# A change to a kernel

A Trainium2 kernel in Tile. Each change is traced through the code before it is run; then its result is given, and at the end why.

## The inputs

From the reference program:

~~~python
D_MODEL = 1024
BATCH = 1
SEQ = 256
DEPTH = 2
CHUNK = 64
Q_BLOCK = 128
NORM_EPS = 1e-6
MLA_HEADS = 8
MLA_Q_LORA = 512
MLA_KV_LORA = 256
MLA_NOPE = 128
MLA_ROPE = 64
MLA_V = 128
MLA_WIDTH = MLA_HEADS * MLA_V
ROPE_BASE = 10000.0
RWKV_HEAD = 64
RWKV_HEADS = D_MODEL // RWKV_HEAD
RWKV_WIDTH = RWKV_HEADS * RWKV_HEAD
RWKV_DECAY_LORA = 64
RWKV_AAA_LORA = 64
RWKV_SHIFT_COLS = 3 * RWKV_WIDTH + RWKV_DECAY_LORA + RWKV_AAA_LORA
RWKV_GN_EPS = 64e-5
GLA_HEADS = 4
GLA_KEY_WIDTH = D_MODEL // 2
GLA_WIDTH = D_MODEL
GLA_DK = GLA_KEY_WIDTH // GLA_HEADS
GLA_DV = GLA_WIDTH // GLA_HEADS
GLA_GATE_LORA = 16
GLA_GATE_NORM = 16.0
IN_SIZES = (
    MLA_Q_LORA, MLA_KV_LORA, MLA_ROPE, MLA_WIDTH,
    RWKV_SHIFT_COLS, RWKV_WIDTH,
    GLA_KEY_WIDTH, GLA_KEY_WIDTH, GLA_WIDTH, GLA_GATE_LORA, GLA_WIDTH,
    D_MODEL, D_MODEL, D_MODEL,
)
N_IN = sum(IN_SIZES)
kernel_name = "hybrid_mla_rwkv7_gla_stream_block"
_first_inputs = setup_inputs
~~~

The reference program's inputs, by name, type and shape:

~~~text
x: float32 [1, 256, 1024]
c: float32 [1, 1024]
positions: int32 [1, 256]
ada_w: float32 [2, 1024, 3072]
ada_b: float32 [2, 3072]
norm_pre: float32 [2, 1024]
norm_post: float32 [2, 1024]
w_in: float32 [2, 1024, 12240]
rwkv_mu: float32 [2, 3200]
mla_q_norm: float32 [2, 512]
mla_kv_norm: float32 [2, 256]
mla_w_uq: float32 [2, 512, 1536]
mla_w_ukv: float32 [2, 256, 2048]
mla_w_o: float32 [2, 1024, 1024]
rwkv_w0: float32 [2, 1024]
rwkv_w2: float32 [2, 64, 1024]
rwkv_a0: float32 [2, 1024]
rwkv_a2: float32 [2, 64, 1024]
rwkv_k_k: float32 [2, 1024]
rwkv_k_a: float32 [2, 1024]
rwkv_r_k: float32 [2, 16, 64]
rwkv_ln_w: float32 [2, 1024]
rwkv_ln_b: float32 [2, 1024]
rwkv_w_o: float32 [2, 1024, 1024]
gla_w2: float32 [2, 16, 512]
gla_b: float32 [2, 512]
gla_norm: float32 [2, 256]
gla_w_o: float32 [2, 1024, 1024]
w_out: float32 [2, 1024, 1024]
~~~

## The kernel

This version passes the check below. Parts that the changes do not touch are left out, as marked.

~~~python
import math
from contextlib import ExitStack
import numpy as np
import concourse.bass as bass
import concourse.tile as tile
from concourse import mybir
from concourse._compat import with_exitstack
F32 = mybir.dt.float32
BF16 = mybir.dt.bfloat16
F32R = mybir.dt.float32r
I32 = mybir.dt.int32
AF = mybir.ActivationFunctionType
ALU = mybir.AluOpType
AX = mybir.AxisListType
PSUM = bass.MemoryType.PSUM
DRAM = bass.MemoryType.DRAM
P = 128
T = 256
D = 1024
KD = 8
# ... lines 21 to 25 left out
GLA_SCALE = 128 ** -0.5
# ... lines 27 to 33 left out
S_GQ, S_GK, S_GV, S_GZ, S_GATE_C = 7, 9, 11, 15, 19
S_CQ, S_CKV, S_MZ, S_GATE_A, S_RZ, S_GATE_B = 29, 31, 32, 36, 40, 44
# ... lines 36 to 42 left out
CHUNK = 1024
# ... lines 44 to 55 left out
        hi = Fraction(round(f * 4096), 4096)
# ... lines 57 to 77 left out
):
    nc = tc.nc
    V, A, G, PE = nc.vector, nc.scalar, nc.gpsimd, nc.tensor
# ... lines 81 to 86 stand in the diff
    ps_m = ctx.enter_context(tc.tile_pool(name="ps_m", bufs=3, space=PSUM))
    xsrc = [x.rearrange("(i p) d -> i p d", p=P), dram.tile([2, P, D], F32, tag="x1", name="x1", bufs=1)]
# ... lines 89 to 103 left out
    ident = cut(P)
    gmask = cut(128)
    amask = cut(P)
    halfsel = cut(2)
    sgn = cut(1)
    one_b = cut(1)
    ifreq = cut(1)
    eps6 = cut(1)
    gneps = cut(1)
# ... lines 113 to 115 left out
    def sums(ps, src, sel):
        for half in range(2):
            PE.matmul(ps[:, half], src[:, half * P:(half + 1) * P], sel, start=True, stop=True)
    def to_rows(pool, src, n, nm):
        hl = pool.tile([P, 2, 2, n], F32R, tag=f"hl{n}", name=f"hl{nm}", bufs=2)
        V.tensor_copy(hl[:, :, 0], src)
        V.tensor_sub(hl[:, :, 1], src, hl[:, :, 0].bitcast(F32))
        ps = ps_m.tile([2 * n, T], F32, tag="m", name=f"ptr{nm}")
        for half in range(2):
            PE.matmul(
                ps[:, half * P:(half + 1) * P], hl[:, half].rearrange("p a b -> p (a b)").bitcast(F32), ident,
                start=True, stop=True)
        rows = pool.tile([2 * n, T], F32R, tag=f"rows{n}", name=f"rows{nm}", bufs=2)
        A.copy(rows, ps)
        return rows
    def spread(ps, rows, j, sel):
# ... lines 132 to 137 stand in the diff
        with tc.tile_pool(name="rope", bufs=1, reuse_waits="tile") as rp:
            posi = rp.tile([P, T], I32, name="posi")
# ... lines 140 to 179 left out
        L = Layer()
        L.par = const.tile([P, NPAR], F32, tag="par", name=f"par{l}", bufs=2)
        nc.sync.dma_start(L.par, par[l])
        L.mod = const.tile([P, 24], F32, tag="mod", name=f"mod{l}", bufs=2)
        L.der = const.tile([P, 25 + 8 + 8 + 8], F32, tag="der", name=f"der{l}", bufs=2)
        L.s1 = const.tile([P, 8], F32, tag="s1", name=f"s1_{l}", bufs=2)
        L.gcol = const.tile([P, 8], F32, tag="gcol", name=f"gcol{l}", bufs=2)
        L.p = lambda n, i=0, w=1: L.par[:, POFF[n] + i:POFF[n] + i + w]
        return L
    def derive(L):
        mu0 = POFF["mu_l"]
        G.tensor_scalar(L.der[:, 0:25], L.par[:, mu0:mu0 + 25], -1.0, 1.0, ALU.mult, ALU.add)
        G.tensor_scalar(L.der[:, 25:41], L.par[:, POFF["w0"]:POFF["w0"] + 16], 0.5, None, ALU.mult)
        G.tensor_scalar(L.der[:, 41:49], L.p("k_a", 0, 8), -1.0, 1.0, ALU.mult, ALU.add)
        L.omm = lambda n, i: L.der[:, POFF[n] - mu0 + i:POFF[n] - mu0 + i + 1]
# ... lines 195 to 200 stand in the diff
    since = [0]
    def interleave():
# ... lines 203 to 206 left out
    def ada_part(L, l, slots, pool=None):
# ... lines 208 to 218 left out
    def start(L, hl, firsts, order):
        hhi, hlo = hl
# ... lines 221 to 224 left out
        xn = pp.tile([P, KD, T], F32, name="xn0")
# ... lines 226 to 228 left out
        for n, src, pool, tag in firsts:
# ... lines 230 to 234 left out
        ss = ps_m.tile([P, T], F32, tag="m", name="ss0")
        for s in range(4):
            sq = pp.tile([P, 2, T], F32, tag="sq", name="sq0", bufs=2)
# ... lines 238 to 241 left out
        A.activation(ri, ss, AF.Sqrt, scale=1.0 / D, bias=eps6)
        V.reciprocal(ri, ri)
        for s in range(4):
            x2 = xn[:, 2 * s:2 * s + 2]
            V.tensor_mul(x2, x2, ri.unsqueeze(1).broadcast_to([P, 2, T]))
# ... lines 247 to 253 stand in the diff
            if what == "a":
                k = len(ks)
# ... lines 256 to 261 left out
            else:
                n, src = firsts[len(slots)][:2]
                w = pp.tile([P, 2, CHUNK], F32, name=f"w_{n}")
                for i in range(2):
                    nc.sync.dma_start(w[:, i], src[:, i * CHUNK:(i + 1) * CHUNK])
                early[n] = banks[len(slots)]
                slots.append((w, early[n]))
# ... lines 269 to 275 stand in the diff
        V.tensor_add(L.mod[:, sc], L.mod[:, sc], L.p("ada_b", 8 + k0, k1 - k0))
        V.scalar_tensor_tensor(L.s1[:, sh], L.mod[:, sc], 1.0, L.p("norm_pre", k0, k1 - k0), ALU.add, ALU.mult)
# ... lines 278 to 280 left out
    def weights(src, name, n=2048, pool=None, sub=None):
# ... lines 282 to 285 left out
                hi, lo = [wts.tile([P, CHUNK], F32R, tag=t, name=f"{t}_{name}", bufs=4) for t in ("hi", "lo")]
            else:
                hi, lo = [pool.tile([P, CHUNK], F32R, name=f"{t}{c}_{name}") for t in ("hi", "lo")]
# ... lines 289 to 294 left out
    def dense(ps, w, kt, i, act):
        ah, al = act
        at = i * kt * P
        hi, lo = w[at // CHUNK]
# ... lines 299 to 319 stand in the diff
    def dense_pair(src, name, act, **how):
        if name in early:
            return early.pop(name)
        w = weights(src, name, **how)
        ps = ps_d.tile([P, 2, T], F32, tag="d", name=f"ps_{name}")
# ... lines 325 to 327 left out
    def split(hi, lo, src, scale=None):
        if scale is None:
            A.copy(hi, src)
            V.tensor_sub(lo, src, hi.bitcast(F32))
        else:
            A.activation(hi, src, AF.Copy, scale=scale)
            V.scalar_tensor_tensor(lo, src, scale, hi.bitcast(F32), ALU.mult, ALU.subtract)
# ... lines 335 to 337 left out
        A.activation(r, r, AF.Sqrt, scale=inv, bias=eps6)
        V.reciprocal(r, r)
        rows = to_rows(pool, r, 1, nm)
        ps = ps_m.tile([P, T], F32, tag="m", name=f"ri{nm}")
        spread(ps, rows, 0, pick1)
        return ps
    def norm_rows(pp, parts, nm):
# ... lines 345 to 349 left out
        A.activation(sm[:, 2:3], sm[:, 2:3], AF.Sqrt, scale=1.0 / D, bias=eps6)
        V.reciprocal(sm[:, 2:3], sm[:, 2:3])
        return sm[:, 2:3]
# ... lines 353 to 364 stand in the diff
    def prenorm(L, hl, pp, xr, i):
        hhi, hlo = hl
# ... lines 367 to 369 left out
        for half in range(2):
# ... lines 371 to 373 left out
            hT = pp.tile([P, 4, P], F32, tag="hT", name="hT", bufs=2)
            for pr in range(2):
                for k in (2 * pr, 2 * pr + 1):
                    kk = half * 4 + k
                    if k % 2:
                        A.activation(hT[:, k], ps[:, k], AF.Identity, scale=L.s1[:, kk:kk + 1], bias=L.mod[:, kk:kk + 1])
# ... lines 380 to 386 stand in the diff
    def rw_prep(L, l, qp, h, sh):
        R = Layer()
        R.vs = rw.tile([P, 4, T], F32, tag="vs", name=f"vs{l}{qp}", bufs=2)
        R.AR = rw.tile([P, 4, 8, 2, 32], F32, tag="AR", name=f"AR{l}{qp}")
        R.BK = rw.tile([P, 4, 8, 2, 32], F32, tag="BK", name=f"BK{l}{qp}")
        R.GC = rw.tile([P, 4, 8], F32, tag="GC", name=f"GC{l}{qp}")
# ... lines 393 to 399 stand in the diff
            ks = rp.tile([P, 4, T], F32, name="ks")
            k2 = rp.tile([P, 4, T], F32, name="k2")
            rs = rp.tile([P, 4, T], F32, name="rs")
            G.memset(E1[:, :, :, 0:1], 1.0)
            for s in range(2):
# ... lines 405 to 423 left out
                    cum.rearrange("p g (c t) -> p (g c) t", t=32), AF.Exp)
                A.activation(E2[:, g2], cum, AF.Exp, scale=-1.0)
# ... lines 426 to 434 stand in the diff
                    g = 2 * s + i
                    j = qp * 4 + g
# ... lines 437 to 461 stand in the diff
                V.tensor_mul(k2[:, g2], k2[:, g2], bc)
                G.tensor_mul(av[:, g2], av[:, g2], k2[:, g2])
# ... lines 464 to 466 left out
                ar = R.AR[:, g2].rearrange("p g c s t -> p (g c) s t")
                bk = R.BK[:, g2].rearrange("p g c s t -> p (g c) s t")
                V.scalar_tensor_tensor(ar[:, :, s], v3(k2[:, g2]), -1.0, e1[:, :, 0:32], ALU.mult, ALU.mult)
# ... lines 470 to 480 stand in the diff
    def rw_chain(L, l, qp, R, orw, rc):
        n = f"{l}{qp}"
        Gm = rc.tile([P, 8, 2, 2, 64], F32, name="Gm")
        for c4 in range(2):
# ... lines 485 to 501 left out
        for g2 in range(2):
# ... lines 503 to 507 left out
        Bb = rc.tile([P, 32, 32], F32, tag="s4", name="Bb", bufs=2)
        for pr in range(2):
# ... lines 510 to 512 left out
        Xb = rc.tile([P, 16, 32], F32, tag="s4", name="Xb", bufs=2)
        G.memset(Xb, 0.0)
        for pr in range(2):
# ... lines 516 to 527 left out
        Xs = rc.tile([P, 8, 2, 32], F32, name="Xs")
        for pr in range(2):
# ... lines 530 to 532 left out
        Y = rc.tile([P, 8, 2, 64], F32, tag="s4", name="Y", bufs=2)
        STs = [rc.tile([P, 4, 2, 64], F32, name=f"ST{i}") for i in range(2)]
        vals = [rc.tile([P, 2, 2, 2, 64], F32, name=f"vals{i}") for i in range(2)]
        for t in STs + vals:
            G.memset(t, 0.0)
        ST = None
        def rows(g2, x):
            return slice(64 * g2 + 32 * x, 64 * g2 + 32 * x + 32)
        def chan(qi):
            return slice(64 * qi, 64 * qi + 64)
        pairs = [(g2, gh) for g2 in range(2) for gh in range(2)]
        def by_token(ch):
            pt = ps_c.tile([P, 3, P], F32, tag="c", name="ptok")
            tk = None
            bks = rc.tile([P, 3 * P], F32, tag="bks", name="bks", bufs=1)
            bk, bv = bks[:, 0:2 * P], bks[:, 2 * P:3 * P]
            G.tensor_copy(bv.rearrange("p (g t) -> p g t", g=4), R.vs[:, :, 32 * ch:32 * ch + 32])
            PE.transpose(pt[:, 2], bv, ident)
            if ch < 7:
                G.tensor_mul(
                    bk.rearrange("p (g t) -> p g t", g=4), R.BK[:, :, ch].rearrange("p g s t -> p g (s t)"),
                    R.GC[:, :, ch:ch + 1].broadcast_to([P, 4, 64]))
                for gh in range(2):
                    PE.transpose(pt[:, gh], bk[:, gh * P:(gh + 1) * P], ident)
                tk = rc.tile([P, 2, P], F32, tag="tok", name="tok", bufs=2)
            for g2, gh in pairs:
                g = 2 * gh + g2
                A.copy(
                    vals[ch % 2][rows(g2, 1 - gh), :, gh, g2],
                    pt[32 * g:32 * g + 32, 2].rearrange("p (q v) -> p q v", q=2))
            if tk is not None:
# ... lines 564 to 674 stand in the diff
            else:
                V.scalar_tensor_tensor(tg, tg, 1.0, po, ALU.add, ALU.mult)
                (V if b == 2 and s == 3 else G).tensor_add(m, m, tg)
    def gla_gates(L, l, krgl, gp):
# ... lines 679 to 685 stand in the diff
            pg = ps_m.tile([P, 2, T], F32, tag="m", name="pg")
            for i in range(2):
                hd = 2 * s + i
# ... lines 689 to 691 left out
        A.activation(ab, ab, AF.Exp, scale=-1.0)
        A.activation(ab, ab, AF.Ln, bias=one_b)
        G.tensor_sub(mn, mn, ab)
        cum = big("cum")
        for hd in range(4):
            V.tensor_tensor_scan(cum[:, hd], m64, mn[:, hd], 0.0, ALU.mult, ALU.add)
        e1, e2, ke = big("e1"), big("e2"), big("ke")
        c4 = cum.rearrange("p h (c t) -> p (h c) t", t=64)
        A.activation(e1, cum, AF.Exp, scale=1.0 / 16)
        A.activation(e2, cum, AF.Exp, scale=-1.0 / 16)
        G.tensor_sub(
            ke.rearrange("p h (c t) -> p (h c) t", t=64),
            c4[:, :, 63:64].broadcast_to([P, 16, 64]), c4)
        A.activation(ke, ke, AF.Exp, scale=1.0 / 16)
# ... lines 706 to 712 stand in the diff
            return gp.tile([P, 2, T], F32, tag="g2", name=name, bufs=3)
        e1, e2, ke, el = gates
        qd = big("qd")
# ... lines 716 to 727 stand in the diff
        ks, qs = far[:, 0], far[:, 1]
        G.tensor_mul(ks[:, :, 0:64], kte[:, :, 0:64], el3[:, :, 1:2].broadcast_to([P, 4, 64]))
        G.tensor_copy(ks[:, :, 64:128], kte[:, :, 64:128])
        G.tensor_copy(qs[:, :, 0:64], qd[:, :, 128:192])
        G.tensor_mul(qs[:, :, 64:128], qd[:, :, 192:256], el3[:, :, 2:3].broadcast_to([P, 4, 64]))
        at = gp.tile([P, 2, 4, P], F32, tag="g4", name="at", bufs=6)
        for st in range(2):
# ... lines 735 to 739 left out
            for hd in range(4):
                PE.matmul(
                    px[:, hd], kte[:, hd, st * P:st * P + 64], qd[:, hd, st * P + 64:(st + 1) * P],
# ... lines 743 to 755 stand in the diff
            else:
                w = weights(win[l, S_GV + hd], f"gv{l}{hd}")
                ps = ps_d.tile([P, 2, T], F32, tag="d", name="ps_gv")
                for st in range(2):
# ... lines 760 to 765 stand in the diff
            V.tensor_copy(S, kv)
            po = ps_m.tile([P, 2, T], F32, tag="m", name="po")
            for dt in range(2):
                dc = slice(dt * P, (dt + 1) * P)
                PE.matmul(po[:, dt, 0:P], v[:, 0, dc], at[:, 0, hd], start=True, stop=True)
# ... lines 771 to 780 stand in the diff
        rn = to_rows(gp, rn, 4, f"g{l}")
        hi = [gp.tile([P, 4, T], F32R, tag="g4", name=f"ghi{i}", bufs=6) for i in range(2)]
        lo = [gp.tile([P, 4, T], F32R, tag="g4", name=f"glo{i}", bufs=6) for i in range(2)]
        for hd in range(4):
            o = og[hd // 2][:, 2 * (hd % 2):2 * (hd % 2) + 2]
            bc = ps_m.tile([P, T], F32, tag="m", name="gbc")
# ... lines 787 to 799 stand in the diff
                return mp.tile([P, 2, T], dt, tag=tag, name=name, bufs=slots[tag])
# ... lines 801 to 810 stand in the diff
            def compress(slot, npair, inv, gname, nm):
                cx, sqs = [], []
                ss = ps_m.tile([P, 2, npair], F32, tag="m", name=f"ss{nm}")
                for s in range(npair):
                    ps = dense_pair(win[l, slot + s], f"{nm}{l}{s}", h)
                    cx.append(pair("cx", "cx"))
# ... lines 817 to 823 stand in the diff
                for s in range(npair):
# ... lines 825 to 829 left out
                    else:
                        parts = rw.tile([P, 2, 2, T], F32R, tag="vs", name=f"ckvp{l}", bufs=2)
                        his.append(parts[:, 0])
# ... lines 833 to 838 stand in the diff
            qn, qr, kn, vm = [], [], [], []
            for s in range(3):
                w = weights(uq[l, s], f"uq{l}{s}")
                for e in range(2):
# ... lines 843 to 845 left out
                    if s < 2:
                        qt = pair("qn", "qk")
                        A.copy(qt, ps)
# ... lines 849 to 864 stand in the diff
                    ps = ps_d.tile([P, 2, T], F32, tag="d", name="ps_uk")
# ... lines 866 to 870 left out
                for st in range(2):
# ... lines 872 to 874 left out
                    A.copy(t, ps)
                    vm.append(t)
# ... lines 877 to 882 stand in the diff
                blocks = [(scs[i][:, cols], i, slice(qt * P, (qt + 1) * P), slice(0, P * (qt + 1)))
                          for qt, cols in ((0, slice(0, P)), (1, slice(P, 384))) for i in range(2)]
# ... lines 885 to 896 left out
                    pr = mp.tile([P, 384], F32, tag="pr", name="pr", bufs=2)
# ... lines 898 to 928 left out
    def rwkv_out(L, l, h, orw, pool):
        hi = rw.tile([P, KD, T], F32R, tag="AR", name=f"rhi{l}")
        lo = rw.tile([P, KD, T], F32R, tag="BK", name=f"rlo{l}")
        zss = [silu2(pool, win[l, S_RZ + s], f"rz{l}{s}", h, "mz", 6) for s in range(4)]
        for s in range(4):
            s2 = slice(2 * s, 2 * s + 2)
            zs = zss[s]
            V.tensor_mul(zs, zs, orw[:, s2])
            split(hi[:, s2], lo[:, s2], zs)
        return hi, lo
    def finish(L, Ln, l, h, merged, roh, fp):
# ... lines 940 to 947 left out
        m2 = [fp.tile([P, KD, T], F32R, name=f"m2{t}") for t in ("hi", "lo")]
# ... lines 949 to 963 left out
        hl = None if Ln is None else new_h(l + 1)
        for i in range(2):
# ... lines 966 to 974 left out
            if Ln is not None:
                nc.scalar.dma_start(xsrc[l + 1][i], xo[i])
                prenorm(Ln, hl, fp, xo[i], i)
                if i == 0:
                    early_v[l + 1] = rw.tile([P, 2, 2, T], F32, tag="vs", name=f"v{l + 1}", bufs=2)
                    evs = []
                    for hd in range(2):
# ... lines 982 to 988 stand in the diff
    L = load_params(0)
    hl = new_h(0)
    with tc.tile_pool(name="pre", bufs=1, side="right", reuse_waits="tile") as pp:
        ct = pp.tile([P, D], F32, tag="adaw", name="ct", bufs=8)
        A.activation(ct, cb, AF.Tanh, scale=0.5)
        V.scalar_tensor_tensor(cb, ct, 1.0, cb, ALU.add, ALU.mult)
        start(L, hl, (
            ("lora0", win[0, S_LORA], ps_d, "d"), ("rk000", win[0, S_RK[0]], ps_d, "d"),
            ("rk001", win[0, S_RK[0] + 1], ps_c, "c"), ("rr000", win[0, S_RR[0]], ps_c, "c"),
            ("rr001", win[0, S_RR[0] + 1], ps_d, "d"), ("rv000", win[0, S_RV[0]], ps_m, "m"),
# ... lines 999 to 1005 stand in the diff
        krgl = lay.tile([P, T], F32, tag="krgl", name=f"krgl{l}")
        orw = rw.tile([P, KD, T], F32, tag="orw", name=f"orw{l}")
        ps = dense_pair(win[l, S_LORA], f"lora{l}", h)
# ... lines 1009 to 1012 left out
        gp = glap.enter_context(tc.tile_pool(name=f"gla{l}", bufs=1, side="right", reuse_waits="tile"))
        gates = gla_gates(L, l, krgl, gp)
# ... lines 1015 to 1021 stand in the diff
            if l + 1 < DEPTH:
# ... lines 1023 to 1037 stand in the diff
                interleave()
            hl = finish(L, Ln, l, h, merged, roh, fp)
        L = Ln
def _perm_r():
    idx = np.empty(1024, np.int64)
    for qp in range(2):
# ... lines 1044 to 1052 left out
    cq, ckv, kr, mz = 0, 512, 768, 832
    rr, rk, rv, wl, al, rz = 1856, 2880, 3904, 4928, 4992, 5056
    gq, gk, gv, gl, gz = 6080, 6592, 7104, 8128, 8144
# ... lines 1056 to 1078 left out
    ident = np.eye(128, dtype=f)
# ... lines 1080 to 1097 left out
    win = i["w_in"][:, :, np.maximum(cols, 0)]
# ... lines 1099 to 1103 left out
    wo = np.stack([i["gla_w_o"], i["mla_w_o"], i["rwkv_w_o"][:, r]], 1)
# ... lines 1105 to 1129 left out
def kernel(**inputs):
# ... lines 1131 to 1134 left out
    for name, a in _layout(inputs).items():
        a = np.ascontiguousarray(a)
        arrays[f"in_{name}_dram"] = a
        args.append(nc.dram_tensor(f"in_{name}_dram", a.shape, mybir.dt.from_np(a.dtype), kind="ExternalInput").ap())
    args.append(nc.dram_tensor("out_0_dram", (256, 1024), F32, kind="ExternalOutput").ap())
# ... lines 1140 to 1143 left out
~~~

## The check

Each version is built for the chip and then run in the instruction-level simulator with its race detector on. The run must end, and the outputs must be finite and agree with the reference within bounds. A version can fail by a data race, a semaphore race, a deadlock, NaN or inf, wrong values, a read of memory that it has not written, or a refusal by the build. The simulator fills memory that was never written with NaN and refuses most reads of bytes that still belong to an earlier tile. Tile gives a tile its slot at its first write; tiles of one tag take their slots in the order in which the code first writes them, while other ready work may be reordered; a deadlock over slots is found when the kernel is built. The race detector takes semaphore waits and drains, with what follows from them, as order. Queue order serves between TensorE's matmuls and transposes, except in the row-tile case below; on another engine it does not order a compute instruction's write after an earlier compute instruction's read, whatever the distance. It also counts as data races, when nothing orders them, two engines on one PSUM bank and 32-partition quadrant, reads included; two matmuls from different row tiles of one tiling mode into one bank and quadrant; and two Pool instructions in which different Q7 cores both read or both write the same 16 partitions, the cores being counted from each operand's start partition. A wait on an engine's compute instruction covers its earlier compute instructions. Most reads of SBUF or PSUM bytes last written under another tensor's name are refused, padding included.

## Change 1, to the kernel above

~~~diff
--- before.py
+++ after.py
@@ -81,6 +81,7 @@
     const = ctx.enter_context(tc.tile_pool(name="const", bufs=1))
     wts = ctx.enter_context(tc.tile_pool(name="wts", bufs=2))
     lay = ctx.enter_context(tc.tile_pool(name="lay", bufs=1))
+    skew = lay.tile([P, 48], F32, name="skew")
     dram = ctx.enter_context(tc.tile_pool(name="dram", bufs=2, space=DRAM))
     ps_d = ctx.enter_context(tc.tile_pool(name="ps_d", bufs=3, space=PSUM))
     ps_c = ctx.enter_context(tc.tile_pool(name="ps_c", bufs=2, space=PSUM))
@@ -132,6 +133,7 @@
         PE.matmul(ps, sel[:, j:j + 1].broadcast_to([sel.shape[0], P]), rows, start=True, stop=True)
     def spread2(ps, rows, j):
         PE.matmul(ps, pick8[:, j:j + 2].rearrange("p a b -> p (a b)"), rows, start=True, stop=True)
+    G.memset(skew, 0.0)
     cosT = const.tile([P, T], F32, name="cosT")
     sinT = const.tile([P, T], F32, name="sinT")
     def rope_tables():
@@ -195,6 +197,9 @@
         L.hw0 = lambda j: L.der[:, 25 + j:26 + j]
         L.ha0 = lambda j: L.der[:, 33 + j:34 + j]
         L.omka = lambda j: L.der[:, 41 + j:42 + j]
+    last = [None]
+    def behind():
+        return tc.issue_after(last[0].ins)
     pending = []
     def ada_later(every, steps):
         pending.extend((every, f) for f in steps)
@@ -247,7 +252,7 @@
         slots, ks = [], []
         def mm(w, ps, k):
             for i in range(2):
-                PE.matmul(
+                last[0] = PE.matmul(
                     ps[:, i], w[:, i, k * P:(k + 1) * P], xn[:, k],
                     start=False, stop=i == 1 and k == KD - 1)
         for what in order:
@@ -269,7 +274,7 @@
                 for k in ks:
                     mm(*slots[-1], k)
         for k in range(KD):
-            split(hhi[:, :, k], hlo[:, :, k], xn[:, k].rearrange("p (a b) -> p a b", a=2))
+            split(hhi[:, k], hlo[:, k], xn[:, k])
     def ada_in(L, k0=0, k1=8):
         sh, sc = slice(k0, k1), slice(8 + k0, 8 + k1)
         V.tensor_add(L.mod[:, sh], L.mod[:, sh], L.p("ada_b", k0, k1 - k0))
@@ -299,21 +304,15 @@
         at %= CHUNK
         seq = [(w_, a_, k) for k in range(kt) for w_, a_ in ((hi, ah), (hi, al), (lo, ah))]
         for i, (wt, act, k) in enumerate(seq):
-            a = act(k)
-            PE.matmul(
-                ps if len(a.shape) == 2 else ps.rearrange("p (a b) -> p a b", a=2),
-                wt[:, at + k * P:at + (k + 1) * P], a,
-                start=i == 0, stop=i == len(seq) - 1,
-            )
+            last[0] = PE.matmul(
+                ps, wt[:, at + k * P:at + (k + 1) * P], act(k), start=i == 0, stop=i == len(seq) - 1)
     def dense_tok(ps, w, kt, n, act, st):
         ah, al = act
         seq = [(j, a_, k) for k in range(kt) for j, a_ in ((0, ah), (0, al), (1, ah))]
         for i, (j, act, k) in enumerate(seq):
-            a = act(k)
             wt = w[k * n // CHUNK][j]
-            PE.matmul(
-                ps, a[:, st * P:(st + 1) * P] if len(a.shape) == 2 else a[:, st],
-                wt[:, k * n % CHUNK:k * n % CHUNK + n],
+            last[0] = PE.matmul(
+                ps, act(k)[:, st * P:(st + 1) * P], wt[:, k * n % CHUNK:k * n % CHUNK + n],
                 start=i == 0, stop=i == len(seq) - 1,
             )
     early, early_v = {}, {}
@@ -353,12 +352,9 @@
     def halves(ap):
         return [ap[:, 0:512], ap[:, 512:D]]
     def new_h(l):
-        hhi = lay.tile([P, 2, KD, P], F32R, tag="hhi", name=f"hhi{l}")
-        hlo = lay.tile([P, 2, KD, P], F32R, tag="hlo", name=f"hlo{l}")
+        hhi = lay.tile([P, KD, T], F32R, tag="hhi", name=f"hhi{l}")
+        hlo = lay.tile([P, KD, T], F32R, tag="hlo", name=f"hlo{l}")
         return hhi, hlo
-    def halves_of(hl):
-        hi, lo = hl
-        return (lambda k: hi[:, :, k]), (lambda k: lo[:, :, k])
     def parts_of(hl):
         hi, lo = hl
         return (lambda k: hi[:, k]), (lambda k: lo[:, k])
@@ -380,7 +376,8 @@
                     else:
                         V.tensor_scalar(hT[:, k], ps[:, k], L.s1[:, kk:kk + 1], L.mod[:, kk:kk + 1], ALU.mult, ALU.add)
                 ks = slice(half * 4 + 2 * pr, half * 4 + 2 * pr + 2)
-                split(hhi[:, i, ks], hlo[:, i, ks], hT[:, 2 * pr:2 * pr + 2])
+                rows = slice(i * P, (i + 1) * P)
+                split(hhi[:, ks, rows], hlo[:, ks, rows], hT[:, 2 * pr:2 * pr + 2])
     def shifted(L, dst, ps, name, i):
         A.activation(dst, ps, AF.Identity, scale=L.omm(name, i))
         V.scalar_tensor_tensor(dst[:, 1:T], ps[:, 0:T - 1], L.p(name, i), dst[:, 1:T], ALU.mult, ALU.add)
@@ -393,7 +390,7 @@
         n = f"{l}{qp}"
         with tc.tile_pool(name=f"rp{n}", bufs=1, side="right", reuse_waits="tile") as rp:
             lora = rp.tile([P, 512], F32, name="lora")
-            nc.sync.dma_start(lora, w2a2[l, :, qp * 512:(qp + 1) * 512])
+            nc.scalar.dma_start(lora, w2a2[l, :, qp * 512:(qp + 1) * 512])
             E1 = rp.tile([P, 4, 8, 33], F32, name="E1")
             E2 = rp.tile([P, 4, T], F32, name="E2")
             av = rp.tile([P, 4, T], F32, name="av")
@@ -426,9 +423,16 @@
                 G.tensor_scalar(av[:, g2], ta, 0.5, 0.5, ALU.mult, ALU.add)
             G.tensor_copy(R.GC, E1[:, :, :, 32])
             ssk = ps_m.tile([P, 2, 8], F32, tag="m", name="ssk")
+            def pair_sums(ps, src, s):
+                with behind():
+                    for i in range(2):
+                        g = 2 * s + i
+                        sums(ps[:, :, 2 * g:2 * g + 2], src[:, i], halfsel)
             for s in range(2):
                 g2 = slice(2 * s, 2 * s + 2)
                 ps = dense_pair(win[l, S_RK[qp] + s], f"rk{n}{s}", h)
+                if s:
+                    pair_sums(ssk, sq, 0)
                 kam = rp.tile([P, 2, T], F32, tag="t2", name="kam", bufs=3)
                 sq = rp.tile([P, 2, T], F32, tag="t2", name="sq", bufs=3)
                 for i in range(2):
@@ -437,25 +441,27 @@
                     shifted(L, ks[:, g], ps[:, i], "mu_k", j)
                     G.tensor_scalar(k2[:, g], ks[:, g], L.p("k_k", j), None, ALU.mult)
                     A.activation(sq[:, i], k2[:, g], AF.Square)
-                    sums(ssk[:, :, 2 * g:2 * g + 2], sq[:, i], halfsel)
                     G.tensor_scalar(kam[:, i], av[:, g], L.p("k_a", j), L.omka(j), ALU.mult, ALU.add)
                 V.tensor_mul(ks[:, g2], ks[:, g2], kam)
-            rn = rp.tile([P, 2, 8], F32, name="rn")
-            A.activation(rn, ssk, AF.Sqrt)
-            V.tensor_scalar_max(rn, rn, 1e-12)
-            V.reciprocal(rn, rn)
-            rn = to_rows(rp, rn, 8, f"rn{n}")
             bonp = ps_m.tile([P, 2, 8], F32, tag="m", name="bonp")
             for s in range(2):
                 g2 = slice(2 * s, 2 * s + 2)
                 ps = dense_pair(win[l, S_RR[qp] + s], f"rr{n}{s}", h)
+                if s == 0:
+                    pair_sums(ssk, sq, 1)
+                    rn = rp.tile([P, 2, 8], F32, name="rn")
+                    A.activation(rn, ssk, AF.Sqrt)
+                    V.tensor_scalar_max(rn, rn, 1e-12)
+                    V.reciprocal(rn, rn)
+                    rn = to_rows(rp, rn, 8, f"rn{n}")
+                else:
+                    pair_sums(bonp, br, 0)
                 br = rp.tile([P, 2, T], F32, tag="t2", name="br", bufs=3)
                 for i in range(2):
                     g = 2 * s + i
                     j = qp * 4 + g
                     shifted(L, rs[:, g], ps[:, i], "mu_r", j)
                     V.scalar_tensor_tensor(br[:, i], rs[:, g], L.p("r_k", j), ks[:, g], ALU.mult, ALU.mult)
-                    sums(bonp[:, :, 2 * g:2 * g + 2], br[:, i], halfsel)
                 bc = ps_m.tile([P, 2, T], F32, tag="m", name="bc")
                 for i in range(2):
                     spread2(bc[:, i], rn, 2 * (2 * s + i))
@@ -470,11 +476,13 @@
                 V.tensor_mul(ar[:, :, 1 - s], v3(rs[:, g2]), e1[:, :, 1:33])
                 G.tensor_mul(bk[:, :, s], v3(av[:, g2]), v3(E2[:, g2]))
                 G.tensor_mul(bk[:, :, 1 - s], v3(ks[:, g2]), v3(E2[:, g2]))
-            bon = rp.tile([P, 2, 8], F32, name="bon")
-            A.copy(bon, bonp)
-            R.bon = to_rows(rw, bon, 8, f"bon{n}")
             for s in range(2):
                 ps = dense_pair(win[l, S_RV[qp] + s], f"rv{n}{s}", h)
+                if s == 0:
+                    pair_sums(bonp, br, 1)
+                    bon = rp.tile([P, 2, 8], F32, name="bon")
+                    A.copy(bon, bonp)
+                    R.bon = to_rows(rw, bon, 8, f"bon{n}")
                 for i in range(2):
                     shifted(L, R.vs[:, 2 * s + i], ps[:, i], "mu_v", qp * 4 + 2 * s + i)
         return R
@@ -564,111 +572,121 @@
                 A.copy(tk, pt[:, 0:2])
             return tk
         ahead = by_token(0)
-        for ch in range(8):
-            last = ch == 7
-            tk = ahead
-            val = vals[ch % 2]
-            def of_state(ps, s):
-                if ST is not None:
+        def steps():
+            nonlocal ahead, ST
+            for ch in range(8):
+                last = ch == 7
+                tk = ahead
+                val = vals[ch % 2]
+                def of_state(ps, s):
+                    if ST is not None:
+                        for g2, gh in pairs:
+                            PE.matmul(
+                                ps[rows(g2, gh)].rearrange("p q v -> p (q v)"), R.AR[:, 2 * gh + g2, ch, s ^ gh],
+                                ST[:, 2 * gh + g2].rearrange("p q v -> p (q v)"), start=True, stop=False)
+                def of_chunk(ps, s, r, g2, gh, qi):
+                    t = 32 * (s ^ gh)
+                    PE.matmul(
+                        ps[rows(g2, gh), qi], Gm[r, ch, qi, gh, t:t + 32], val[r, qi, gh, g2],
+                        start=ST is None, stop=ST is None or qi == 1)
+                z = ps_c.tile([P, 2, 64], F32, tag="c", name="z")
+                of_state(z, 0)
+                for qi in range(2):
+                    for g2, gh in pairs:
+                        of_chunk(z, 0, rows(g2, 1 - gh), g2, gh, qi)
+                zs = rc.tile([P, 2, 64], F32, tag="zs", name="zs", bufs=2)
+                V.tensor_copy(zs, z)
+                u = ps_c.tile([P, 2, 64], F32, tag="c", name="u")
+                for qi in range(2):
                     for g2, gh in pairs:
                         PE.matmul(
-                            ps[rows(g2, gh)].rearrange("p q v -> p (q v)"), R.AR[:, 2 * gh + g2, ch, s ^ gh],
-                            ST[:, 2 * gh + g2].rearrange("p q v -> p (q v)"), start=True, stop=False)
-            def of_chunk(ps, s, r, g2, gh, qi):
-                t = 32 * (s ^ gh)
-                PE.matmul(
-                    ps[rows(g2, gh), qi], Gm[r, ch, qi, gh, t:t + 32], val[r, qi, gh, g2],
-                    start=ST is None, stop=ST is None or qi == 1)
-            z = ps_c.tile([P, 2, 64], F32, tag="c", name="z")
-            of_state(z, 0)
-            for qi in range(2):
+                            u[rows(g2, gh), qi], Xs[rows(g2, gh), ch, qi], zs[rows(g2, gh), qi],
+                            start=True, stop=True)
                 for g2, gh in pairs:
-                    of_chunk(z, 0, rows(g2, 1 - gh), g2, gh, qi)
-            zs = rc.tile([P, 2, 64], F32, tag="zs", name="zs", bufs=2)
-            V.tensor_copy(zs, z)
-            u = ps_c.tile([P, 2, 64], F32, tag="c", name="u")
-            for qi in range(2):
-                for g2, gh in pairs:
-                    PE.matmul(
-                        u[rows(g2, gh), qi], Xs[rows(g2, gh), ch, qi], zs[rows(g2, gh), qi],
-                        start=True, stop=True)
-            for g2, gh in pairs:
-                V.tensor_copy(val[rows(g2, gh), :, gh, g2], u[rows(g2, gh)])
-            if not last:
-                ahead = by_token(ch + 1)
-                sp = ps_c.tile([P, 4, 64], F32, tag="c", name="sp")
-                for gh in range(2):
-                    for qi in range(2):
-                        PE.matmul(
-                            sp[chan(qi), 2 * gh:2 * gh + 2].rearrange("p g v -> p (g v)"), tk[:, gh, chan(qi)],
-                            val[:, qi, gh].rearrange("p g v -> p (g v)"), start=True, stop=True)
-                STn = STs[ch % 2]
-                if ST is None:
-                    for qi in range(2):
-                        V.tensor_copy(STn[chan(qi), :, qi], sp[chan(qi)])
-                else:
-                    gst = rc.tile([P, 4, 64], F32, tag="gst", name="gst", bufs=1)
-                    for qi in range(2):
-                        G.tensor_mul(
-                            gst[chan(qi)], ST[chan(qi), :, qi],
-                            R.GC[chan(qi), :, ch:ch + 1].broadcast_to([64, 4, 64]))
-                    for qi in range(2):
-                        V.tensor_add(STn[chan(qi), :, qi], sp[chan(qi)], gst[chan(qi)])
-            y = ps_c.tile([P, 2, 64], F32, tag="c", name="y")
-            of_state(y, 1)
-            for qi in range(2):
-                for g2, gh in pairs:
-                    of_chunk(y, 1, chan(g2), g2, gh, qi)
-            A.copy(Y[:, ch], y)
-            if not last:
-                ST = STn
-        mean = rc.tile([P, 16], F32, name="mean")
-        var = rc.tile([P, 16], F32, name="var")
-        Yh = Y.rearrange("p c q v -> p (c q) v")
-        V.tensor_reduce(mean, Yh, AX.X, ALU.add)
-        V.tensor_scalar_mul(mean, mean, 1.0 / 64)
-        V.tensor_sub(Yh, Yh, mean.unsqueeze(2).broadcast_to([P, 16, 64]))
-        ysq = rc.tile([P, 16, 64], F32, tag="s4", name="ysq", bufs=2)
-        A.activation(ysq, Yh, AF.Square)
-        V.tensor_reduce(var, ysq, AX.X, ALU.add)
-        A.activation(var, var, AF.Sqrt, scale=1.0 / 64, bias=gneps)
-        V.reciprocal(var, var)
-        V.tensor_mul(Yh, Yh, var.unsqueeze(2).broadcast_to([P, 16, 64]))
-        for c4 in range(2):
-            ps = ps_c.tile([P, 4, P], F32, tag="c", name="yT")
-            for cc in range(4):
-                PE.transpose(ps[:, cc], Y[:, 4 * c4 + cc].rearrange("p q d -> p (q d)"), ident)
-            for g in range(4):
-                j = qp * 4 + g
-                A.activation(
-                    orw[:, j, c4 * P:(c4 + 1) * P].rearrange("p (c t) -> p c t", t=32),
-                    ps[:, :, rows(g % 2, g // 2)], AF.Identity, scale=L.p("ln_w", j), bias=L.p("ln_b", j))
-        for s in range(2):
-            bc = ps_c.tile([P, 2, T], F32, tag="c", name="bc2")
-            for i in range(2):
-                spread2(bc[:, i], R.bon, 2 * (2 * s + i))
-            bv = rc.tile([P, 2, T], F32, tag="vb", name="bv", bufs=2)
-            V.tensor_mul(bv, R.vs[:, 2 * s:2 * s + 2], bc)
-            o = orw[:, qp * 4 + 2 * s:qp * 4 + 2 * s + 2]
-            G.tensor_add(o, o, bv)
+                    V.tensor_copy(val[rows(g2, gh), :, gh, g2], u[rows(g2, gh)])
+                if not last:
+                    ahead = by_token(ch + 1)
+                    sp = ps_c.tile([P, 4, 64], F32, tag="c", name="sp")
+                    for gh in range(2):
+                        for qi in range(2):
+                            PE.matmul(
+                                sp[chan(qi), 2 * gh:2 * gh + 2].rearrange("p g v -> p (g v)"), tk[:, gh, chan(qi)],
+                                val[:, qi, gh].rearrange("p g v -> p (g v)"), start=True, stop=True)
+                    STn = STs[ch % 2]
+                    if ST is None:
+                        for qi in range(2):
+                            V.tensor_copy(STn[chan(qi), :, qi], sp[chan(qi)])
+                    else:
+                        gst = rc.tile([P, 4, 64], F32, tag="gst", name="gst", bufs=1)
+                        for qi in range(2):
+                            G.tensor_mul(
+                                gst[chan(qi)], ST[chan(qi), :, qi],
+                                R.GC[chan(qi), :, ch:ch + 1].broadcast_to([64, 4, 64]))
+                        for qi in range(2):
+                            V.tensor_add(STn[chan(qi), :, qi], sp[chan(qi)], gst[chan(qi)])
+                y = ps_c.tile([P, 2, 64], F32, tag="c", name="y")
+                of_state(y, 1)
+                for qi in range(2):
+                    for g2, gh in pairs:
+                        of_chunk(y, 1, chan(g2), g2, gh, qi)
+                A.copy(Y[:, ch], y)
+                if not last:
+                    ST = STn
+            mean = rc.tile([P, 16], F32, name="mean")
+            var = rc.tile([P, 16], F32, name="var")
+            Yh = Y.rearrange("p c q v -> p (c q) v")
+            V.tensor_reduce(mean, Yh, AX.X, ALU.add)
+            V.tensor_scalar_mul(mean, mean, 1.0 / 64)
+            V.tensor_sub(Yh, Yh, mean.unsqueeze(2).broadcast_to([P, 16, 64]))
+            ysq = rc.tile([P, 16, 64], F32, tag="s4", name="ysq", bufs=2)
+            A.activation(ysq, Yh, AF.Square)
+            V.tensor_reduce(var, ysq, AX.X, ALU.add)
+            A.activation(var, var, AF.Sqrt, scale=1.0 / 64, bias=gneps)
+            V.reciprocal(var, var)
+            V.tensor_mul(Yh, Yh, var.unsqueeze(2).broadcast_to([P, 16, 64]))
+            for c4 in range(2):
+                ps = ps_c.tile([P, 4, P], F32, tag="c", name="yT")
+                for cc in range(4):
+                    PE.transpose(ps[:, cc], Y[:, 4 * c4 + cc].rearrange("p q d -> p (q d)"), ident)
+                for g in range(4):
+                    j = qp * 4 + g
+                    A.activation(
+                        orw[:, j, c4 * P:(c4 + 1) * P].rearrange("p (c t) -> p c t", t=32),
+                        ps[:, :, rows(g % 2, g // 2)], AF.Identity, scale=L.p("ln_w", j), bias=L.p("ln_b", j))
+            for s in range(2):
+                bc = ps_c.tile([P, 2, T], F32, tag="c", name="bc2")
+                for i in range(2):
+                    spread2(bc[:, i], R.bon, 2 * (2 * s + i))
+                bv = rc.tile([P, 2, T], F32, tag="vb", name="bv", bufs=2)
+                V.tensor_mul(bv, R.vs[:, 2 * s:2 * s + 2], bc)
+                o = orw[:, qp * 4 + 2 * s:qp * 4 + 2 * s + 2]
+                G.tensor_add(o, o, bv)
+        return steps
     def silu2(pool, src, name, h, tag, bufs=2):
         ps = dense_pair(src, name, h)
         t = pool.tile([P, 2, T], F32, tag=tag, name="tz", bufs=bufs)
         A.activation(t, ps, AF.Tanh, scale=0.5)
         V.scalar_tensor_tensor(t, t, 1.0, ps, ALU.add, ALU.mult)
         return t
-    def project(pool, l, b, gate_slot, h, oh, merged, tag, bufs=2, ahead=1):
+    def project(pool, l, b, gate_slot, h, oh, merged, tag, bufs=2, ahead=1, hooks=()):
         def gate(s):
             pg = dense_pair(win[l, gate_slot + s], f"gt{l}{b}{s}", h)
             tg = pool.tile([P, 2, T], F32, tag=tag, name="tg", bufs=bufs)
             A.activation(tg, pg, AF.Tanh, scale=0.5)
             return tg
+        hooks = dict(hooks)
         tgs = [gate(s) for s in range(ahead)]
         for s in range(4):
             if s + ahead < 4:
                 tgs.append(gate(s + ahead))
             tg = tgs[s]
+            if ("gate", s) in hooks:
+                with behind():
+                    hooks["gate", s]()
             po = dense_pair(wo[l, b, s], f"wo{l}{b}{s}", oh)
+            if ("wo", s) in hooks:
+                with behind():
+                    hooks["wo", s]()
             m = merged[:, 2 * s:2 * s + 2]
             if b == 0:
                 V.scalar_tensor_tensor(m, tg, 1.0, po, ALU.add, ALU.mult)
@@ -679,7 +697,7 @@
         def big(name):
             return gp.tile([P, 4, T], F32, tag="g4", name=name, bufs=6)
         w2 = gp.tile([P, 512], F32, tag="g2", name="gw2", bufs=3)
-        nc.sync.dma_start(w2[64:80], gw2[l])
+        nc.scalar.dma_start(w2[64:80], gw2[l])
         ab = big("ab")
         mn = big("mn")
         for s in range(2):
@@ -706,7 +724,7 @@
         el = gp.tile([P, 16], F32, name="el")
         G.tensor_copy(el, e1.rearrange("p h (c t) -> p (h c) t", t=64)[:, :, 63])
         return e1, e2, ke, el
-    def gla(L, l, h, gates, merged, gp):
+    def gla(L, l, h, gates, merged, gp, steps):
         def big(name):
             return gp.tile([P, 4, T], F32, tag="g4", name=name, bufs=6)
         def small(name):
@@ -716,12 +734,15 @@
         for s in range(2):
             g2 = slice(2 * s, 2 * s + 2)
             ps = dense_pair(win[l, S_GQ + s], f"gq{l}{s}", h)
-            V.scalar_tensor_tensor(qd[:, g2], ps, GLA_SCALE, e1[:, g2], ALU.mult, ALU.mult)
+            A.activation(qd[:, g2], ps, AF.Copy, scale=GLA_SCALE)
+            V.tensor_mul(qd[:, g2], qd[:, g2], e1[:, g2])
         for s in range(2):
             g2 = slice(2 * s, 2 * s + 2)
             ps = dense_pair(win[l, S_GK + s], f"gk{l}{s}", h)
-            V.tensor_mul(e2[:, g2], e2[:, g2], ps)
-            V.tensor_mul(ke[:, g2], ke[:, g2], ps)
+            kk = small("kk")
+            A.copy(kk, ps)
+            V.tensor_mul(e2[:, g2], e2[:, g2], kk)
+            V.tensor_mul(ke[:, g2], ke[:, g2], kk)
         ki, kte = e2, ke
         el3 = el.rearrange("p (h c) -> p h c", c=4)
         far = gp.tile([P, 2, 4, P], F32, tag="g4", name="far", bufs=6)
@@ -743,13 +764,12 @@
                     start=True, stop=True)
             V.tensor_mul(at[:, st], pa, amask.unsqueeze(1).broadcast_to([P, 4, P]))
             A.copy(at[0:64, st, :, 64:128], px)
-        kt = gp.tile([P, 4, P], F32, name="kt")
-        pk = ps_m.tile([P, 4, P], F32, tag="m", name="pk")
-        for hd in range(4):
-            PE.transpose(pk[:, hd], ks[:, hd], ident)
-        A.copy(kt, pk)
         og = [big(f"og{i}") for i in range(2)]
         ss = ps_m.tile([P, 2, 4], F32, tag="m", name="gss")
+        sqs = []
+        def row_sums(hd):
+            with behind():
+                sums(ss[:, :, hd:hd + 1], sqs[hd][:, 0], one_b)
         for hd in range(4):
             if l in early_v and hd < 2:
                 v = early_v[l][:, hd]
@@ -760,6 +780,15 @@
                     dense_tok(ps[:, st], w, KD, 256, h, st)
                 v = gp.tile([P, 2, T], F32, tag="v", name="v", bufs=2)
                 A.copy(v, ps)
+            if hd == 0:
+                with behind():
+                    kt = gp.tile([P, 4, P], F32, name="kt")
+                    pk = ps_m.tile([P, 4, P], F32, tag="m", name="pk")
+                    for i in range(4):
+                        PE.transpose(pk[:, i], ks[:, i], ident)
+                    A.copy(kt, pk)
+            else:
+                row_sums(hd - 1)
             kv = ps_m.tile([P, T], F32, tag="m", name="kv")
             PE.matmul(kv, kt[:, hd], v[:, 0], start=True, stop=True)
             S = gp.tile([P, T], F32, tag="S", name="S", bufs=2)
@@ -771,10 +800,12 @@
                 PE.matmul(po[:, dt, P:T], v[:, 1, dc], at[:, 1, hd], start=True, stop=False)
                 PE.matmul(po[:, dt, P:T], S[:, dc], qs[:, hd], start=False, stop=True)
             sq = small("gsq")
+            sqs.append(sq)
             A.activation(sq, po, AF.Square)
             V.tensor_copy(og[hd // 2][:, 2 * (hd % 2):2 * (hd % 2) + 2], po)
-            G.tensor_add(sq[:, 0], sq[:, 0], sq[:, 1])
-            sums(ss[:, :, hd:hd + 1], sq[:, 0], one_b)
+            V.tensor_add(sq[:, 0], sq[:, 0], sq[:, 1])
+        zss = [silu2(gp, win[l, S_GZ], f"gz{l}0", h, "g2", 3)]
+        row_sums(3)
         rn = gp.tile([P, 2, 4], F32, name="grn")
         A.activation(rn, ss, AF.Sqrt, scale=1.0 / 256, bias=eps6)
         V.reciprocal(rn, rn)
@@ -787,13 +818,14 @@
             spread(bc, rn, hd, pick4)
             for dt in range(2):
                 V.scalar_tensor_tensor(o[:, dt], o[:, dt], L.p("gla_norm", dt), bc, ALU.mult, ALU.mult)
-            zs = silu2(gp, win[l, S_GZ + hd], f"gz{l}{hd}", h, "g2", 3)
-            G.tensor_mul(o, o, zs)
+            if hd:
+                zss.append(silu2(gp, win[l, S_GZ + hd], f"gz{l}{hd}", h, "g2", 3))
+            G.tensor_mul(o, o, zss[hd])
             s2 = slice(2 * (hd % 2), 2 * (hd % 2) + 2)
             split(hi[hd // 2][:, s2], lo[hd // 2][:, s2], o)
         oh = ((lambda k: hi[k // 4][:, k % 4]), (lambda k: lo[k // 4][:, k % 4]))
-        project(gp, l, 0, S_GATE_C, h, oh, merged, "g2", 3)
-    def mla(L, l, h, krgl, merged, filler):
+        project(gp, l, 0, S_GATE_C, h, oh, merged, "g2", 3, hooks={("wo" if l == 0 else "gate", 0): steps})
+    def mla(L, l, h, krgl, merged, filler, steps):
         with tc.tile_pool(name=f"mla{l}", bufs=1, side="right", reuse_waits="tile") as mp:
             slots = {"cx": 3, "rot": 2, "cv": 4, "qk": 6}
             def pair(name, tag, dt=F32):
@@ -801,10 +833,11 @@
             def rotate(ps, name):
                 a = pair("rota", "rot")
                 b = pair("rotb", "rot")
-                V.tensor_mul(a, ps, cosT.unsqueeze(1).broadcast_to([P, 2, T]))
+                A.copy(a, ps)
                 for q in range(4):
                     src, dst = slice(32 * (q ^ 1), 32 * (q ^ 1) + 32), slice(32 * q, 32 * q + 32)
-                    V.tensor_mul(b[dst], ps[src], sinT[src].unsqueeze(1).broadcast_to([32, 2, T]))
+                    V.tensor_mul(b[dst], a[src], sinT[src].unsqueeze(1).broadcast_to([32, 2, T]))
+                V.tensor_mul(a, a, cosT.unsqueeze(1).broadcast_to([P, 2, T]))
                 r = pair(name, "cx")
                 G.tensor_add(r, a, b)
                 return r
@@ -817,7 +850,7 @@
                     A.copy(cx[s], ps)
                     sq = pair("csq", "rot")
                     A.activation(sq, ps, AF.Square)
-                    G.tensor_add(sq[:, 0], sq[:, 0], sq[:, 1])
+                    V.tensor_add(sq[:, 0], sq[:, 0], sq[:, 1])
                     sums(ss[:, :, s:s + 1], sq[:, 0], one_b)
                 ri = rms_row(mp, ss, inv, nm)
                 his, los = [], []
@@ -833,6 +866,16 @@
                         los.append(parts[:, 1])
                     split(his[s], los[s], cx[s])
                 return (lambda k: his[k // 2][:, k % 2]), (lambda k: los[k // 2][:, k % 2])
+            pk = ps_m.tile([P, T], F32, tag="m", name="pkr")
+            for q in range(2):
+                PE.matmul(pk[64 * q:64 * q + 64], ident[0:64, 0:64], krgl[0:64, :], start=True, stop=True)
+            kr = mp.tile([P, T], F32, tag="kr", name="kr", bufs=1)
+            krb = pair("krb", "rot")[:, 0]
+            V.tensor_mul(kr, pk, cosT)
+            for q in range(4):
+                src, dst = slice(32 * (q ^ 1), 32 * (q ^ 1) + 32), slice(32 * q, 32 * q + 32)
+                V.tensor_mul(krb[dst], pk[src], sinT[src])
+            G.tensor_add(kr, kr, krb)
             cq = compress(S_CQ, 2, 1.0 / 512, "q_norm", "cq")
             ckv = compress(S_CKV, 1, 1.0 / 256, "kv_norm", "ckv")
             zss = [silu2(mp, win[l, S_MZ + s], f"mz{l}{s}", h, "mz", 6) for s in range(2)]
@@ -849,16 +892,6 @@
                         qn.append(qt)
                     else:
                         qr.append(rotate(ps, "qr"))
-            pk = ps_m.tile([P, T], F32, tag="m", name="pkr")
-            for q in range(2):
-                PE.matmul(pk[64 * q:64 * q + 64], ident[0:64, 0:64], krgl[0:64, :], start=True, stop=True)
-            kr = mp.tile([P, T], F32, tag="kr", name="kr", bufs=1)
-            krb = pair("krb", "rot")[:, 0]
-            V.tensor_mul(kr, pk, cosT)
-            for q in range(4):
-                src, dst = slice(32 * (q ^ 1), 32 * (q ^ 1) + 32), slice(32 * q, 32 * q + 32)
-                V.tensor_mul(krb[dst], pk[src], sinT[src])
-            G.tensor_add(kr, kr, krb)
             def keys_values(n):
                 w = weights(ukv[l, 2 * n], f"uk{l}{n}", 1024)
                 for e in range(2):
@@ -877,6 +910,8 @@
             his, los = [], []
             for n in range(2):
                 keys_values(n)
+            with behind():
+                steps()
             for s in range(4):
                 po = None
                 scs = [ps_m.tile([P, 384], F32, tag="m", name="sc") for _ in range(2)]
@@ -982,7 +1017,7 @@
                         w = weights(win[l + 1, S_GV + hd], f"gv{l + 1}{hd}")
                         evs.append((w, ps_d.tile([P, 2, T], F32, tag="d", name="ps_gv")))
                 for hd, (w, ps) in enumerate(evs):
-                    dense_tok(ps[:, i], w, KD, 256, halves_of(hl), i)
+                    dense_tok(ps[:, i], w, KD, 256, parts_of(hl), i)
                     if i == 1:
                         A.copy(early_v[l + 1][:, hd], ps)
         return hl
@@ -999,7 +1034,7 @@
         ), "aWaWaWaWaWaWaa")
     rw = ctx.enter_context(tc.tile_pool(name="rw", bufs=1))
     for l in range(DEPTH):
-        h = halves_of(hl)
+        h = parts_of(hl)
         derive(L)
         merged = lay.tile([P, KD, T], F32, tag="merged", name=f"merged{l}")
         sh = lay.tile([P, T], F32, tag="sh", name=f"sh{l}")
@@ -1015,7 +1050,7 @@
         R = rw_prep(L, l, 0, h, sh)
         Ln = None
         with tc.tile_pool(name=f"rc{l}0", bufs=1, reuse_waits="tile") as rc:
-            rw_chain(L, l, 0, R, orw, rc)
+            steps = rw_chain(L, l, 0, R, orw, rc)
             if l == 0:
                 ada_later(4, [lambda s=s, L=L: ada_part(L, 0, (s,)) for s in range(8, 12)])
                 ada_later(1, [lambda L=L: ada_gate(L)])
@@ -1023,15 +1058,15 @@
                 Ln = load_params(l + 1)
                 ada_later(6, [lambda s=s, L=Ln, l=l: ada_part(L, l + 1, (s,)) for s in range(12)])
                 ada_later(1, [lambda L=Ln: ada_in(L), lambda L=Ln: ada_gate(L)])
-            gla(L, l, h, gates, merged, gp)
+            gla(L, l, h, gates, merged, gp, steps)
             glap.close()
             if l == 0:
                 rope_tables()
             R = rw_prep(L, l, 1, h, sh)
         with tc.tile_pool(name=f"rc{l}1", bufs=1, reuse_waits="tile") as rc:
-            rw_chain(L, l, 1, R, orw, rc)
+            steps = rw_chain(L, l, 1, R, orw, rc)
             roh = []
-            mla(L, l, h, krgl, merged, lambda pool: roh.extend(rwkv_out(L, l, h, orw, pool)))
+            mla(L, l, h, krgl, merged, lambda pool: roh.extend(rwkv_out(L, l, h, orw, pool)), steps)
         with tc.tile_pool(name=f"fin{l}", bufs=1, side="right", reuse_waits="tile") as fp:
             while pending:
                 since[0] = 99
~~~

### Trace

1. Hunks in order.
 - New `skew` [P,48] F32 in `lay`, with a Pool memset.
 - `last`/`behind()` wrap `tc.issue_after`; `mm`, `dense` and `dense_tok` store their matmul in `last[0]`.
 - `hhi`/`hlo` go from [P,2,KD,P] to [P,KD,T]; `halves_of` goes, `parts_of` is used; `split` slices follow.
 - `lora` and `w2` load through the scalar queue.
 - `rw_prep`: sums into `ssk`/`bonp` (tag "m") are delayed by one dense pair; tag "t2" is read later.
 - `rw_chain`: everything after `by_token(0)` becomes `steps`.
 - `project` gains `hooks`.
 - `gla`: ACT evacuates PSUM for q and k (`kk`, tag "g2"), `kt` is built inside the loop, `row_sums` is delayed, the first `silu2` is hoisted.
 - `mla`: `rotate` goes through an ACT copy, one add moves to Vector, the `kr` block moves to the front, `steps` is called before attention.
 - Call sites.

2. `skew`: 48*4 = 192 bytes per partition, written once and never read. G is bound before the memset. Growth is under 1 KiB, and no complete total can be formed. No reader exists, so neither stale bytes nor values arise.

3. Can `last[0]` be None at the first `behind()`? Layer 0 takes `lora0`, `rk000` and so on from `early`, so no `dense` has to run. `start` runs earlier, and its `last[0] = PE.matmul(` inside `mm` fills the cell by item assignment, so no nonlocal is needed. `steps` has `last = ch == 7`: that is local to `steps`, while `behind` closes over the outer list. `steps` calls no `dense`. The edge always points from a later traced instruction to an earlier one, so the edges alone form no cycle.

4. h layout. `start` writes `hhi[:, k]`, [P,256], from `xn[:, k]`, [P,256]. `prenorm` writes `hhi[:, ks, rows]`, [P,2,128], from `hT[:, 2 * pr:2 * pr + 2]`, [P,2,128]. `ks` for half 1, pr 1 is 6:8, and `rows` for i=1 is 128:256, so i in 0..1 and k in 0..7 cover the tile. `dense` reads `hi[:, k]`, 256 columns, into a 256-column output. In `finish`, does `dense_tok(..., parts_of(hl), i)` at i=0 read unwritten columns? It reads `[:, 0:128]` of each k, written by `prenorm(..., 0)` just before. At i=1 it reads 128:256. Closed.

5. `rw_prep` sums. Trip s=0 of rk writes `sq0`; at s=1 `pair_sums(ssk, sq, 0)` runs before `sq` is rebound. "t2" order: sq0, kam0, sq1, kam1, br0, br1, three slots. kam1 may take kam0's slot, whose reader `V.tensor_mul(ks...)` was traced before. sq1 is read at rr s=0, before br0. br0 is read at rr s=1 before the rebinding, br1 at rv s=0. Columns 2g:2g+2 for g=0..3 fill all 8 of `ssk` before `A.activation(rn, ssk, AF.Sqrt)`, and all of `bonp` before `A.copy(bon, bonp)`. Each matmul is start and stop, so clearing `has_written` over the bank costs nothing: the Trainium skill's PSUM page says `first_mm` clears bits and leaves data.

6. Do the "m" slots deadlock in layer 0, where `rv000` holds one of three? First writes: ssk, ptr(rn), bc0, bonp, bc1, ptr(bon). At ptr(rn): rv000 and ssk, the latter read already. At bonp: rv000, bc0, bonp. At bc1: bc0 must be free, and its readers were traced in trip 0. At ptr(bon): rv000, with bonp and bc1 already read. Every wait is on earlier work. The cell holds; `rn` is created at rr s=0 before `spread2(bc...)`.

7. `steps` as a closure. `nonlocal ahead, ST` binds names set in `rw_chain`. ch=0: ST None, so `of_state` is skipped and STs[0] is written. ch=1: ST=STs[0], writes STs[1]. ch=6 writes STs[0]; ch=7 reads it, and `ahead` holds token 7, whose tk is None and unused. `R` and `L` are parameters of their own call, so later rebinding in the layer loop does not reach them. `rc` stays open through `gla` and `mla`.

8. Lifetimes across the delay. qp=0: R.AR, BK, GC (one slot each) are read in `steps` inside `gla`, before `rw_prep(..., 1)` writes them again. qp=1: `steps` runs before the attention loop; `rwkv_out` reuses tags AR and BK and reads `orw`, but the printed call of `filler` is left out; it lies after line 885, past `steps`. The risk is "vs", two slots: `ckvp` in `compress` is now written before `steps` reads `R.vs` of qp=1. Live then is only vs{l}1, since vs{l}0 was last read by `steps` of qp=0. In layer 1, early_v is last read at `hd < 2` in `gla`, before vs11. Never three live. "rows8" in `rw` has two slots, with one bon row live.

9. Hooks. Layer 0 key ("wo",0): `steps` is traced after `po` is filled and before it is read; it holds one "d" slot, while `steps` takes only "c". Layer 1 key ("gate",0) comes after two gates. Other `project` calls get `dict(())`. The "c" tiles are written in traced order: z, u, ptok, sp, y, each evacuated in the same trip.

10. `gla`. `kk` is [P,2,T] like `ps`; ACT Copy with scale then Vector multiply gives the old product. `kt` is formed at hd==0 from `ks` before the first `kt[:, hd]` read; for early_v that branch still runs, with `last[0]` from gk. `row_sums(hd-1)` for hd=1,2,3, then `row_sums(3)`, write columns 0..3 before the Sqrt. "m": gss, kv, po, three slots as needed, kv read by the S copy. "g2", three slots: sq3 and tz0 coexist; sq2 was read at hd=3. zss[1] is written after sq3 is read. "g4": at og0 the tiles ab, mn, cum, e1 are finished or replaced by qd, far and at; qd, far, at, og0, og1 fit in six.

11. `rotate`: `A.copy(a, ps)`, then `V.tensor_mul(b[dst], a[src], sinT[src]...)`. Two SBUF inputs: do they start in different quadrants, the hang case of the Trainium skill's Vector page? q=0 gives src 32:64 for both, q=3 gives 64:96 for both; equal each time. The cos multiply overwrites `a` after four sin reads on the same engine; queue order would not serve for that, but Tile records the write after reads and emits its wait. `b` is fully written over q=0..3 before the Pool add.

12. `kr` block first: `krgl` is written before `mla`, and `cosT` by `rope_tables` before `rw_prep(..., 1)` in layer 0. The `pk` bank is freed by five Vector reads. krb uses one of two "rot" slots, read by the add. Both matmuls use rows 0:64, one row tile.

13. Scalar-queue loads are plain copies, and the Trainium skill's DMA page lets ACT issue them through HWDGE. `w2[64:80]` is unchanged in shape. `V.tensor_add(sq[:, 0], ...)` has both inputs at partition 0.

14. Pool cores: `gst` with `chan(1)` and `by_token` both read `R.GC`. Do the moved steps loosen this? `by_token(ch+1)` still precedes `gst(ch)` in the trace, and STn feeds the next gst. A loosened order would need scheduler behaviour that is not printed.

15. Weighing: no certain fault was met. The riskiest new access is `ckvp` on tag "vs" while `R.vs` of qp=1 awaits `steps`; `bufs=2` closes it, with the qp=0 tile already dead. Small doubt remains over scheduling with the new edges and over left-out lines. The forecast is a pass.

Verdict before the run: it passes the check (chance of passing: 87 in 100).

### Result

The version passed the check. It also gave the right result on a Trainium2 chip.

## Why change 1 passed

A near version read memory that it had not written, or went out of bounds:

~~~text
RuntimeError: Attempt to read data for sbuf tensor og0_1150 (id: 180) accessed memory that's potentially conflicting with
  - e2_406 (line 698, id: 62)
~~~

From that version to this one:

~~~diff
--- before.py
+++ after.py
@@ -785,6 +785,6 @@
                     kt = gp.tile([P, 4, P], F32, name="kt")
                     pk = ps_m.tile([P, 4, P], F32, tag="m", name="pk")
-                    for hd in range(4):
-                        PE.transpose(pk[:, hd], ks[:, hd], ident)
+                    for i in range(4):
+                        PE.transpose(pk[:, i], ks[:, i], ident)
                     A.copy(kt, pk)
             else:
~~~

The easiest place to break is the block moved into the head loop of `gla` under `if hd == 0:`. Its transposes sit inside `for hd in range(4)`, so a second loop over `hd` there would overwrite the head number. Python keeps the last value, 3, for the rest of the first trip.

That is the near version. Its first trip reads `kt[:, hd]` and `at[:, 0, hd]` with 3, and `og[hd // 2][:, 2 * (hd % 2):2 * (hd % 2) + 2]` becomes `og[1][:, 2:4]`. The later trips, with 1, 2 and 3, write `og[0][:, 2:4]`, `og[1][:, 0:2]` and `og[1][:, 2:4]`. Nothing writes `og[0][:, 0:2]`, yet the norm loop reads it at `o = og[hd // 2]...` with head 0. The message agrees: `og0_1150` is read over bytes of `e2_406`, an earlier tile of the same tag "g4". That the read is the one in the norm loop is likely; the message names only the tiles.

The passing lines, `for i in range(4):` with `pk[:, i], ks[:, i]`, leave `hd` at 0, so all four column pairs are written. Before this change the transposes ran ahead of the head loop, which then set `hd` itself, so reuse of the name did no harm. Python's scoping, seen in the code, decides the case.

The trace in hindsight. The forecast was right. Step 10 is nearest: "`kt` is formed at hd==0 from `ks` before the first `kt[:, hd]` read". It settles order, but never asks whether the inner loop keeps `hd`, nor which halves of `og` get written, so the decisive line was not tested.

Step 8 on `filler` and step 12 on `rope_tables` filling `cosT` rested partly on left-out lines. Step 14 closed the `R.GC` question on unprinted scheduler behaviour. The simulator run shows no race reported there in this build; the chip run gave the right result, which does not prove an order.

To carry over. When a block with its own loop is moved into another loop, check that its loop variable differs from the outer one, then list which slices of each output tile the outer trips write.
